# A change to a kernel

A Trainium2 kernel in raw Bass. Each change is traced through the code before it is run; then its result is given, and at the end why.

## The inputs

From the reference program:

~~~python
D_MODEL = 1024
BATCH = 1
SEQ = 128
DEPTH = 2
DEC_BATCH = 1
DEC_SEQ = 512
PAST_LEN = 128
GRID_W = 64
MIX_W = D_MODEL
N_HEADS = 4
QK_DIM = 64
V_DIM = 2 * QK_DIM
ATTN_W = N_HEADS * V_DIM
F_GROUPS = 4
F_CH = (MIX_W - ATTN_W) // F_GROUPS
FOURIER_W = F_GROUPS * F_CH
QK_W = N_HEADS * 2 * QK_DIM
IN_W = 2 * QK_W + ATTN_W + FOURIER_W
ROPE_THETA = 10000.0
Q_BLOCK = 128
D_FF = 2816
N_EXPERTS = 8
TOP_K = 2
D_FF_E = 1024
N_DENSE = (DEPTH + 1) // 2
N_MOE = DEPTH // 2
N_MOD = 6
EPS = 1e-6
kernel_name = "hybrid_diffattn_fnet_prefix_dit_step"
_drawn_inputs = setup_inputs
def setup_inputs(seed: int = 0) -> dict:
    key = jax.random.key(seed)
    ks = jax.random.split(key, 24)
    D = D_MODEL
    def nrm(k, shape, s):
        return jax.random.normal(k, shape, jnp.float32) * s
    return {
        "x_prompt": nrm(ks[0], (BATCH, SEQ, D), 1.0),
        "x_sample": nrm(ks[1], (DEC_BATCH, DEC_SEQ, D), 1.0),
        "cache_k": nrm(ks[2], (DEC_BATCH, DEPTH, PAST_LEN, N_HEADS, 2, QK_DIM), 1.0),
        "cache_v": nrm(ks[3], (DEC_BATCH, DEPTH, PAST_LEN, N_HEADS, V_DIM), 1.0),
        "c": nrm(ks[4], (DEC_BATCH, D), 1.0),
        "c_ctx": nrm(ks[5], (D,), 1.0),
        "g_attn_pre": 1.0 + nrm(ks[6], (DEPTH, D), 0.05),
        "g_attn_post": 1.0 + nrm(ks[7], (DEPTH, D), 0.05),
        "g_ffn_pre": 1.0 + nrm(ks[8], (DEPTH, D), 0.05),
        "g_ffn_post": 1.0 + nrm(ks[9], (DEPTH, D), 0.05),
        "w_ada": nrm(ks[10], (DEPTH, D, N_MOD * D), 0.5 * D ** -0.5),
        "b_ada": nrm(ks[11], (DEPTH, N_MOD * D), 0.01),
        "w_in": nrm(ks[12], (DEPTH, D, IN_W), D ** -0.5),
        "lam_params": nrm(ks[13], (DEPTH, 4, QK_DIM), 0.1),
        "g_subln": 1.0 + nrm(ks[14], (DEPTH, V_DIM), 0.05),
        "w_fnet": nrm(ks[15], (DEPTH, F_GROUPS, F_CH, F_CH), F_CH ** -0.5),
        "w_out": nrm(ks[16], (DEPTH, MIX_W, D), MIX_W ** -0.5),
        "w_gate": nrm(ks[17], (N_DENSE, D, D_FF), D ** -0.5),
        "w_up": nrm(ks[18], (N_DENSE, D, D_FF), D ** -0.5),
        "w_down": nrm(ks[19], (N_DENSE, D_FF, D), D_FF ** -0.5),
        "w_router": nrm(ks[20], (N_MOE, D, N_EXPERTS), D ** -0.5),
        "e_gate": nrm(ks[21], (N_MOE, N_EXPERTS, D, D_FF_E), D ** -0.5),
        "e_up": nrm(ks[22], (N_MOE, N_EXPERTS, D, D_FF_E), D ** -0.5),
        "e_down": nrm(ks[23], (N_MOE, N_EXPERTS, D_FF_E, D), D_FF_E ** -0.5),
    }
def setup_inputs(seed=0):
    import zlib
    import numpy as np
    out = dict(_drawn_inputs(seed))
    spreads = {}
    factors = {}
    for name, (base, spread) in spreads.items():
        noise = np.random.default_rng([zlib.crc32(name.encode()), seed]).standard_normal(out[name].shape)
        drawn = base * np.exp(spread * noise) if base else spread * noise
        out[name] = __import__('jax').numpy.asarray(drawn.astype(out[name].dtype))
    for name, factor in factors.items():
        out[name] = (out[name] * factor).astype(out[name].dtype)
    return out
~~~

## The kernel

This version passes the check below. Parts that the changes do not touch are left out, as marked.

~~~python
import math
from contextlib import ExitStack
import numpy as np
import concourse.bass as bass
from concourse import mybir
from concourse.alu_op_type import AluOpType as ALU
F32 = mybir.dt.float32
F32R = mybir.dt.float32r
U32 = mybir.dt.uint32
I32 = mybir.dt.int32
ACT = mybir.ActivationFunctionType
AX = mybir.AxisListType
D = 1024
KC = D // 128
L = 2
T_LAT, T_CTX, PAST = 512, 128, 128
T = T_LAT + T_CTX
NT = T // 128
# ... lines 19 to 22 left out
RING = 3
FIRST = 8
# ... lines 25 to 37 left out
ADA_STEPS = ((1, 1, 1, 1, 2), (1, 1, 1, 1, 0))
SH_A, SC_A, GT_A, SH_F, SC_F, GT_F = range(6)
V_BADA, V_GAPRE, V_GAPOST, V_GFPRE, V_GFPOST, V_C, V_CTX, V_SUB = 0, 48, 56, 64, 72, 80, 88, 96
def plan_units():
    units = [("ada", 0, u) for u in range(FIRST)]
# ... lines 43 to 57 left out
def stat_no(l, kind, t=0):
    if kind == "pre_a" and l == 0:
# ... lines 60 to 62 left out
    base = {"post_a": 6 + 21 * l, "pre_f": 6 + 21 * l, "post_f": 16 + 21 * l, "pre_a": 16}[kind]
# ... lines 64 to 68 left out
def stat_col(l, kind, t=0):
    return l * 40 + {"pre_a": 0, "sub": 20, "post_a": 5, "pre_f": 10, "post_f": 15}[kind] + t
# ... lines 71 to 85 left out
        before, k = self.total[b], self.per.get(b, 0) if self.i is not None else 0
# ... lines 87 to 89 left out
def build(nc, dram, out):
# ... lines 91 to 93 left out
    with ExitStack() as ctx:
# ... lines 95 to 104 left out
        x = sb("x", [128, NT, D])
# ... lines 106 to 108 left out
        y_h = at("y_h", [128, 2, D], F32R, x_off + 6144)
# ... lines 110 to 115 left out
        junk = at("junk", [128, NT, D], F32, act_off)
        o_all = at("o_all", [128, NT, H * V], F32, act_off + half_kc)
        probs = at("probs", [128, 2, 2, T], F32, act_off + 3 * half_kc)
        o_sq = at("o_sq", [128, NT, H * V], F32, act_off + 3 * half_kc)
        eacc = at("eacc", [128, NT, D], F32, act_off)
        xg = at("xg", [128, KC, 2, SLOTS], F32R, act_off + 20480)
        y_l = [at("y_l0", [128, D], F32R, act_off + 36864), at("y_l1", [128, D], F32R, x_off + 14336)]
# ... lines 123 to 132 left out
        aT = at("aT", [128, 2, T], F32, m_off + 45056)
# ... lines 134 to 140 left out
        acc = at("acc", [128, NT, D], F32, m_off + 25600)
        z = at("z", [128, NT, D], F32, m_off + 25600)
        ht_h = at("ht_h", [128, NT, D], F32R, m_off)
        ht_l = at("ht_l", [128, NT, D], F32R, m_off + 20480)
        junk2 = at("junk2", [128, NT, D], F32, m_off)
# ... lines 146 to 148 left out
        gate_bc = sb("gate_bc", [128, 2, D])
# ... lines 150 to 154 left out
        ident, rot, c128, s128 = (consts[:, 128 * i:128 * (i + 1)] for i in range(4))
# ... lines 156 to 163 left out
        vcol = sb("vcol", [128, L, 128])
        modc = sb("modc", [128, L, 48, 2])
        mulc = sb("mulc", [128, 2 * L, KC, 2])
# ... lines 167 to 213 left out
        x_wait = nc.dram_tensor("x_wait", (128, NT, D), F32, kind="Internal").ap()
        assert top[0] <= nc.sbuf_usable_end, top[0]
        ps = ctx.enter_context(nc.psum_tensor("ps", [128, 8 * BANK], F32))
        def bank(b, lo, hi):
            return ps[:, b * BANK + lo:b * BANK + hi]
# ... lines 219 to 224 left out
        bank_full = [sem(f"bank_full{b}") for b in range(8)]
        bank_free = [sem(f"bank_free{b}") for b in range(8)]
        params_landed, x_landed = sem("params_landed"), sem("x_landed")
# ... lines 228 to 232 left out
        arow_ready, mod_ready, mul_ready = sem("arow_ready"), sem("mod_ready"), sem("mul_ready")
        ssq_ready, rstd_ready = sem("ssq_ready"), sem("rstd_ready")
        z_ready = sem("z_ready")
        nrm_v_ready, nrm_h_ready, hn_ready = sem("nrm_v_ready"), sem("nrm_h_ready"), sem("hn_ready")
        q_out, k_out, f_out, v_out = sem("q_out"), sem("k_out"), sem("f_out"), sem("v_out")
        rope_ready = sem("rope_ready")
        nmax_ready, exp_ready, a_ready, aT_ready = sem("nmax_ready"), sem("exp_ready"), sem("a_ready"), sem("aT_ready")
# ... lines 240 to 256 left out
        dve_step = sem("dve_step")
# ... lines 258 to 261 left out
        def low_made(eng, n):
            if n < FIRST and n % 2 == 0:
# ... lines 264 to 267 left out
        def _(pe):
            mm = nc.tensor.matmul
            def fill(key, b):
                before = fills.next(key, b)
                if not (isinstance(before, int) and before == 0):
                    pe.wait_ge(bank_free[b], before)
# ... lines 274 to 286 left out
            def ada(n, b=7):
# ... lines 288 to 290 left out
                fill(("ada_row", l, u), b)
# ... lines 292 to 295 left out
                last.then_inc(bank_full[b], 1)
            def ada_turn(n, b=7):
                _, l, u = units[n]
                pe.wait_ge(arow_ready, l * 24 + u + 1)
                fill(("ada_col", l, u), b)
# ... lines 301 to 303 left out
                last.then_inc(bank_full[b], 1)
            def turn_norm(l, kind, product):
# ... lines 306 to 308 left out
                def turn(c):
                    b = 4 + 2 * (c % 2)
                    fill(("turn", m, c), b)
                    for t in range(NT):
                        last = nc.tensor.transpose(bank(b, t * 128, (t + 1) * 128), z[:, t, c * 128:(c + 1) * 128], ident)
                    last.then_inc(bank_full[b], 1)
# ... lines 315 to 323 left out
            def first_products(n, keys):
                def product(k):
                    if k == 0:
                        pe.wait_ge(wl_ready, n + 1)
                        fill(keys[0], 0)
                        fill(keys[1], 2)
                    for j, b in ((0, 0), (1, 2)):
# ... lines 331 to 333 left out
                        if k == KC - 1:
                            last.then_inc(bank_full[b], 1)
                return product
            def router_products(k):
                if k == 0:
                    fill(("router",), 0)
# ... lines 340 to 343 left out
                if k == KC - 1:
                    last.then_inc(bank_full[0], 1)
            def proj_in(l):
                for u in range(1, 6):
                    n = unit_no["in", l, u]
                    pe.wait_ge(wl_ready, n + 1)
                    for j in range(2):
                        c = 2 * u + j
                        b = 2 * (c % 4)
                        fill(("in", l, c), b)
                        three([bank(b, 0, HALF), bank(b + 1, 0, HALF)],
                              lambda w, k, j=j: w[:, k * COLS + j * 128:k * COLS + j * 128 + 128],
                              [(0, HALF), (HALF, T)], n % RING, range(KC)).then_inc(bank_full[b], 1)
                all_read()
                for c in range(2 * H):
                    pe.wait_ge(q_out if c % 2 == 0 else k_out, H * l + c // 2 + 1)
                    fill(("rot", l, c), c)
                    mm(bank(c, 0, T_LAT), rot, (qT if c % 2 == 0 else kT)[:, c // 2, 0:T_LAT],
                       start=True, stop=True).then_inc(bank_full[c], 1)
                for u in range(6, 8):
                    n = unit_no["in", l, u]
                    pe.wait_ge(wl_ready, n + 1)
                    for t in range(NT):
                        b = (5 * (u - 6) + t) % 8
                        fill(("val", l, u - 6, t), b)
                        for k in range(KC):
                            for i, (xp, w) in enumerate(((hn_h, wh), (hn_h, wl), (hn_l, wh))):
                                last = mm(bank(b, 0, COLS), xp[:, k, t * 128:(t + 1) * 128],
                                          w[n % RING][:, k * COLS:(k + 1) * COLS],
                                          start=(k == 0 and i == 0), stop=(k == KC - 1 and i == 2))
                        last.then_inc(bank_full[b], 1)
                all_read()
            def attention(l):
                n = unit_no["in", l, 7] + 1
                pe.wait_ge(v_out, 2 * NT * (l + 1))
# ... lines 379 to 394 stand in the diff
                                  start=(i == 0), stop=(i == len(tiles) - 1))
                    last.then_inc(bank_full[6], 1)
                for s, (h, t) in enumerate(steps):
                    pe.wait_ge(rope_ready, 2 * H * l + 2 * h + 2)
                    fill(("score", l, s), 0)
                    for m in range(2):
                        q = qT[64 * m:64 * m + 64, h, t * 128:(t + 1) * 128]
                        if t < 4:
                            for j in range(2):
                                last = mm(bank(2 * m + j, 0, HALF), q, kT[64 * m:64 * m + 64, h, j * HALF:(j + 1) * HALF],
                                          start=True, stop=True)
                        else:
                            last = mm(bank(2 * m, 0, T_CTX), q, kT[64 * m:64 * m + 64, h, T:T + T_CTX],
                                      start=True, stop=True)
                    last.then_inc(bank_full[0], 1)
                    if turn is not None:
# ... lines 411 to 425 stand in the diff
            def fourier(l):
                for i, m in enumerate((c128, s128)):
                    fill(("m12", l, i), i)
                    mm(bank(i, 0, 512), m, w_fn[:, :], start=True, stop=True).then_inc(bank_full[i], 1)
                pe.wait_ge(m12_ready, 2 * (l + 1))
                for t in range(NT):
                    for g2 in range(2):
                        b = 2 + (2 * t + g2) % 6
                        fill(("z", l, t, g2), b)
                        for g in (2 * g2, 2 * g2 + 1):
                            last = mm(bank(b, 256 * (g % 2), 256 * (g % 2) + 256), fT[:, g, t * 128:(t + 1) * 128],
                                      m12[:, g, :, :].rearrange("p a e -> p (a e)"), start=True, stop=True)
                        last.then_inc(bank_full[b], 1)
                all_read()
                pe.wait_ge(o_ready, 20 * (l + 1) + l + 1)
                for h in range(H):
                    b = 2 * h
                    fill(("sub", l, h), b)
                    for t in range(NT):
                        last = nc.tensor.transpose(bank(b, t * 128, (t + 1) * 128), o_all[:, t, h * V:(h + 1) * V], ident)
                    last.then_inc(bank_full[b], 1)
# ... lines 447 to 449 left out
                for i, name in enumerate(("cos", "sin")):
                    n = unit_no[name, l, 0]
                    pe.wait_ge(wl_ready, n + 1)
                    for g in range(G):
                        if i == 0:
                            fill(("mf", l, g), g)
# ... lines 456 to 461 left out
                        if i == 1:
                            last.then_inc(bank_full[g], 1)
                        elif g == G - 1:
                            last.then_inc(sums_used, 1)
                fill(("mfc", l), 4)
# ... lines 467 to 471 left out
                last.then_inc(bank_full[4], 1)
                all_read()
            def gate_rows(g):
                pe.wait_ge(gcol_ready, g + 1)
                for cond in range(2):
                    for hf in range(2):
                        b = 4 + 2 * cond + hf
                        fill(("gate_bc", g, cond, hf), b)
                        for c in range(4):
                            last = mm(bank(b, c * 128, (c + 1) * 128), gcol[:, 4 * hf + c, cond:cond + 1].broadcast_to([128, 128]),
                                      ident, start=True, stop=True)
                        last.then_inc(bank_full[b], 1)
            def proj_out(l):
                pe.wait_ge(mf_ready, 2 * G * (l + 1))
                pe.wait_ge(mxa_ready, H * (l + 1))
                for hf in range(2):
                    for kh in range(2):
                        n = unit_no["out", l, 2 * hf + kh]
                        pe.wait_ge(wl_ready, n + 1)
                        for t in range(NT):
                            b = (5 * hf + t) % 8
                            if kh == 0:
                                fill(("mix", l, hf, t), b)
# ... lines 495 to 500 left out
                            if kh == 1:
                                last.then_inc(bank_full[b], 1)
                            elif t == NT - 1:
                                last.then_inc(sums_used, 1)
            def hidden(l, key, n0, i, slots, k):
                for part, name in enumerate(("gate", "up")):
# ... lines 507 to 509 left out
                    for j in range(2):
                        b = 2 * j
                        fill((key, name, j), b)
                        three([bank(b, 0, HALF), bank(b + 1, 0, HALF)],
                              lambda w, kk, j=j: w[:, kk * COLS + j * 128:kk * COLS + j * 128 + 128],
                              [(0, HALF), (HALF, T)], slots[part], range(KC)).then_inc(bank_full[b], 1)
            def down(l, key, n, i, slot, k):
                pe.wait_ge(wl_ready, n + 1 + i * k)
                pe.wait_ge(hid_ready, 2 + (i * 2 if k else 2 * (N_BLK - 1)))
                for t in range(NT):
                    for hf in range(2):
                        r = 2 * t + hf
                        b = 4 + r % 4
                        fill((key, "down", r), b)
                        for f in range(2):
                            for j, (xp, w) in enumerate(((hid_h, wh), (hid_h, wl), (hid_l, wh))):
                                last = mm(bank(b, 0, 512), xp[:, f, t * 128:(t + 1) * 128],
                                          w[slot][:, f * D + hf * 512:f * D + hf * 512 + 512],
                                          start=(f == 0 and j == 0), stop=(f == 1 and j == 2))
                        last.then_inc(bank_full[b], 1)
# ... lines 530 to 541 left out
            def gather(key, chunks):
                for c in chunks:
                    b = c % 4
                    fill((key, "xg", c), b)
# ... lines 546 to 549 left out
                    last.then_inc(bank_full[b], 1)
            def experts():
                def turn_back(t):
                    for i, src in enumerate((hn_h, hn_l)):
                        b = 2 + 2 * ((2 * t + i) % 3)
                        fill(("ht", i, t), b)
                        for c in range(KC):
                            last = nc.tensor.transpose(bank(b, c * 128, (c + 1) * 128),
                                                       src[:, c, t * 128:(t + 1) * 128].bitcast(F32), ident)
                        last.then_inc(bank_full[b], 1)
                pe.wait_ge(lgT_ready, 1)
                fill(("logits",), 0)
                for t in range(NT):
                    last = nc.tensor.transpose(bank(0, t * E, (t + 1) * E), lgT[0:E, t * 128:(t + 1) * 128], ident[0:E, 0:E])
                last.then_inc(bank_full[0], 1)
# ... lines 565 to 569 left out
                fill(("pos",), 0)
                mm(bank(0, 0, NT * E), tri, sel[:, :, :].rearrange("p t e -> p (t e)"), start=True, stop=False)
                mm(bank(0, 0, NT * E), ones[:, :], csel[:, :, :].rearrange("p t e -> p (t e)"), start=False, stop=True)
                mm(bank(0, NT * E, (NT + 1) * E), ones[:, :], tsel[:, :], start=True, stop=True).then_inc(bank_full[0], 1)
# ... lines 574 to 576 left out
                def turn(i, tiles):
                    pe.wait_ge(xg_act, 4 + i * 4)
                    pe.wait_ge(xg_dve, 4 + i * 4)
                    for j, (kind, q) in enumerate(EXP_UNITS):
                        w_h, w_l = wh[(N_STATIC + j) % RING], wl[(N_STATIC + j) % RING]
                        pe.wait_ge(wl_ready, N_STATIC + j + 1 + i * N_EU)
                        if kind != "down":
                            b = 2 * (q % 2) + (kind == "up")
                            fill(("exp", kind, q), b)
# ... lines 586 to 591 left out
                            last.then_inc(bank_full[b], 1)
                        else:
                            pe.wait_ge(ehid_ready, q + 1 + i * EXP_BLK)
                            for st in range(tiles):
                                for hf in range(2):
                                    b = 4 + 2 * st + hf
                                    if q == 0:
                                        fill(("y", st, hf), b)
                                    for f in range(2):
                                        for p, (xp, w) in enumerate(((ehid_h, w_h), (ehid_h, w_l), (ehid_l, w_h))):
                                            last = mm(bank(b, 0, 512), xp[:, f, st * 128:(st + 1) * 128],
                                                      w[:, f * D + hf * 512:f * D + hf * 512 + 512],
                                                      start=(q == 0 and f == 0 and p == 0),
                                                      stop=(q == EXP_BLK - 1 and f == 1 and p == 2), skip_group_check=True)
                                    if q == EXP_BLK - 1:
                                        last.then_inc(bank_full[b], 1)
                            if q < EXP_BLK - 1:
                                last.then_inc(sums_used, 1)
                            elif tiles == 1:
                                for hf in range(2):
                                    fill(("y", 1, hf), 6 + hf)
                                    pe.nop().then_inc(bank_full[6 + hf], 1)
                        if j == 1:
                            for st, b in ((0, 2), (1, 3)):
                                fill(("pickT", st), b)
                                for t in range(4):
                                    last = nc.tensor.transpose(bank(b, t * 128, (t + 1) * 128),
                                                               pick[:, t, st * 128:(st + 1) * 128].bitcast(F32), ident)
                                last.then_inc(bank_full[b], 1)
                            fill(("pickT", 2), 4)
                            for st in range(2):
                                last = nc.tensor.transpose(bank(4, st * 128, (st + 1) * 128),
                                                           pick[:, 4, st * 128:(st + 1) * 128].bitcast(F32), ident)
                            last.then_inc(bank_full[4], 1)
                            fill(("gslot",), 5)
# ... lines 627 to 630 left out
                            last.then_inc(bank_full[5], 1)
# ... lines 632 to 637 left out
                    for r in range(2 * NT):
                        t, hf = divmod(r, 2)
                        fill(("scatter", r), r % 4)
                        for st in range(tiles):
                            for p, yy in enumerate((y_h[:, st, :], y_l[st][:, :])):
                                last = mm(bank(r % 4, 0, 512), pickT[:, st, t * 128:(t + 1) * 128],
                                          yy[:, hf * 512:(hf + 1) * 512],
                                          start=(st == 0 and p == 0), stop=(st == tiles - 1 and p == 1))
                        last.then_inc(bank_full[r % 4], 1)
# ... lines 647 to 660 left out
            fill(("lam",), 0)
            pe.wait_ge(lam_v, 1)
            mm(bank(0, 0, 2 * L), ones[0:64, :], lam2[:, :, :].rearrange("p l a -> p (l a)"),
               start=True, stop=True).then_inc(bank_full[0], 1)
            pe.wait_ge(cond_ready, 1)
            pe.wait_ge(dft_ready, 1)
            for u in range(FIRST):
# ... lines 668 to 670 left out
            ada_turn(FIRST - 1, 5)
            for l in range(L):
                turn_norm(l, "pre_a", first_products(unit_no["in", l, 0], [("in", l, 0), ("in", l, 1)]))
# ... lines 674 to 680 left out
        def full(eng, key, i=0, back=0):
            b, first, k = fills.named[key]
            first -= back * k
            eng.wait_ge(bank_full[b], first + i * k if k else first)
# ... lines 685 to 704 left out
        def _(sp):
            sp.dma_start(consts[:, :], dram["consts"]).then_inc(params_landed, 16)
            sp.dma_start(vcol[:, :, :], dram["vcol"]).then_inc(params_landed, 16)
            sp.dma_start(lamt[:, :, :], dram["lam"]).then_inc(params_landed, 16)
            sp.dma_start(w_rt[:, :, :], dram["w_router"]).then_inc(params_landed, 16)
            sp.dma_start(w_fn[:, :], dram["w_fnet"][0]).then_inc(params_landed, 16)
            def unit(n, i=0, k=0, slot=None):
                s = n % RING
                if k:
                    sp.wait_ge(wl_ready, n - RING + 1 + i * k)
                elif n >= RING:
                    low_made(sp, n - RING)
                src = dram["stream"][n] if not k else dram["stream"][bass.ds(n + i * k, 1)].rearrange("a p n -> p (a n)")
                sp.dma_start(raw[s][:, :], src).then_inc(raw_landed[s], 16)
            def expert(e, turn):
                for j in range(N_EU):
                    m = N_STATIC + j
# ... lines 722 to 728 stand in the diff
            for l in range(L):
                first = unit_no["in", l, 0]
                while n < first + RING + 1:
                    unit(n)
                    n += 1
                multiplied(sp, first)
                sp.dma_start(kT[:, :, T_LAT:T], dram["cache_k"][l]).then_inc(cache_landed, 16)
                sp.dma_start(vt[:, NT, :], dram["cache_v"][l]).then_inc(cache_landed, 16)
                ready = unit_no["in", l, 7] + 1
                while n < ready + RING:
                    unit(n)
                    n += 1
                sp.wait_ge(k_out, H * (l + 1))
                sp.wait_ge(v_out, 2 * NT * (l + 1))
                sp.dma_start(out["new_k"][l], kT[:, :, T:T + T_CTX]).then_inc(stored, 16)
# ... lines 744 to 750 left out
                while n < body:
# ... lines 752 to 759 left out
                while n <= last:
                    unit(n)
                    n += 1
            while n < N_STATIC:
# ... lines 764 to 778 left out
        def _(pool):
# ... lines 780 to 782 left out
            steps = [0]
# ... lines 784 to 787 left out
            def rsqrt(l, kind, width, no, count=1):
                c = stat_col(l, kind, no)
                pool.wait_ge(ssq_ready, stat_no(l, kind, no))
                nc.gpsimd.tensor_scalar(msq[:, c:c + count], ssq[:, c:c + count], 1.0 / width, EPS, ALU.mult, ALU.add).then_inc(pool_step, 1)
                steps[0] += 1
                pool.wait_ge(pool_step, steps[0])
                nc.gpsimd.tensor_tensor(rstd[:, c:c + count], msq[:, c:c + count], mhalf[:, 0:count], ALU.pow).then_inc(rstd_ready, 1)
            def two_norms(first, second):
                for t in range(NT + 1):
                    if t < NT:
                        rsqrt(*first, D, t)
                    if t:
                        rsqrt(*second, D, t - 1)
            n = 0
            def upto(n1):
                nonlocal n
                while n < n1:
                    split(n)
                    n += 1
            for l in range(L):
# ... lines 808 to 817 stand in the diff
                two_norms((l, "post_a"), (l, "pre_f"))
                if l == 0:
                    upto(unit_no["gate", l, 0] + 2)
                    full(pool, ("turn", 1, KC - 1))
                    nc.gpsimd.memset(acc[:, :, :], 0.0).then_inc(acc_zero, 1)
                if l == 0:
                    last = unit_no["down", l, N_BLK - 1]
                    trips = (last + 1 - n) // RING
                    with pool.Fori(0, trips) as i:
                        for j in range(RING):
                            split(n + j, i, RING)
                    n += trips * RING
                    upto(last + 2)
                else:
                    for j in range(RING):
                        split(n + j)
# ... lines 834 to 842 left out
                if l + 1 < L:
                    two_norms((l, "post_f"), (l + 1, "pre_a"))
                else:
                    for t in range(NT):
                        rsqrt(l, "post_f", D, t)
        @block.scalar
        def _(act):
# ... lines 850 to 852 left out
                act.wait_ge(raw_landed[s], 16 * (n // RING + 1) + i * (16 * (k // RING)))
                if not k and n >= RING:
                    multiplied(act, n - RING)
                nc.scalar.copy(wh[s][:, :], raw[s][:, :]).then_inc(wh_ready, 1)
            def square(l, kind, src, t, to):
                c = stat_col(l, kind, t)
                nc.scalar.activation(to[:, t, :], src[:, t, :], ACT.Square, accum_out=ssq[:, c:c + 1]).then_inc(ssq_ready, 1)
            def two_norms(first, second, to):
                r = 2 * first[0] + (first[1] == "post_f")
                for t in range(NT + 1):
                    if t < NT:
                        act.wait_ge(y_ready, NT * r + t + 1)
                        square(*first, acc, t, to)
                    if t:
                        act.wait_ge(x_ready, NT * r + t)
                        square(*second, x, t - 1, to)
            def norm_high(l, kind):
                m = 2 * l + (kind == "pre_f")
                sh = SH_A if kind == "pre_a" else SH_F
                for c in range(KC):
                    b = fills.named["turn", m, c][0]
                    full(act, ("turn", m, c))
                    if c >= 2:
                        act.wait_ge(hn_ready, KC * m + c - 1)
                    for cond, (lo, hi) in enumerate(((0, T_LAT), (T_LAT, T))):
                        nc.scalar.activation(nrm_v[:, c % 2, lo:hi], ps[:, b * BANK + lo:b * BANK + hi], ACT.Identity,
                                             bias=modc[:, l, sh * KC + c, cond:cond + 1], scale=mulc[:, m, c, cond:cond + 1]).then_inc(nrm_v_ready, 1)
                    act.wait_ge(nrm_v_ready, 2 * (KC * m + c + 1))
                    nc.scalar.copy(hn_h[:, c, :], nrm_v[:, c % 2, :]).then_inc(nrm_h_ready, 1)
                    act.nop().then_inc(bank_free[b], 1)
            n = 0
            def ahead(stage):
                nonlocal n
                while n < min(stage + RING, N_STATIC):
                    split(n)
                    n += 1
            act.wait_ge(params_landed, 80)
            cs = cond_s[:, :, :]
            vc = vcol[:, 0, V_C:V_C + 16].rearrange("p (a c) -> p c a", a=2)
            nc.scalar.activation(cs, vc, ACT.Silu).then_inc(cond_act, 1)
            act.wait_ge(cond_act, 1)
            nc.scalar.copy(cond_p[:, :, 0:2], cs).then_inc(cond_act, 1)
            nc.scalar.copy(dft_h[:, :], consts[:, 256:512]).then_inc(act_const, 1)
            nc.scalar.copy(rt_h[:, :, :], w_rt[:, :, :]).then_inc(act_const, 1)
            full(act, ("lam",))
# ... lines 898 to 904 stand in the diff
            for l in range(L):
                n_in = unit_no["in", l, 0]
                norm_high(l, "pre_a")
                for u in range(6):
                    ahead(n_in + u)
                    for j in range(2):
                        c = 2 * u + j
                        if c < 4:
                            full(act, ("in", l, c))
                            nc.scalar.copy(qT[:, c, :].rearrange("p (a n) -> p a n", a=2), pair(2 * (c % 4))).then_inc(q_out, 1)
                            act.wait_ge(q_out, H * l + c + 1)
                            act.nop().then_inc(bank_free[2 * (c % 4)], 1)
                        if c >= 8:
                            full(act, ("in", l, c))
                            nc.scalar.copy(fT[:, c - 8, :].rearrange("p (a n) -> p a n", a=2), pair(2 * (c % 4))).then_inc(f_out, 1)
# ... lines 920 to 924 left out
                def turned(s):
                    full(act, ("aT", l, s))
                    w = T if s % NT < 4 else 128
                    nc.scalar.copy(aT[:, s % 2, 0:w], bank(4, 0, w)).then_inc(aT_ready, 1)
                    act.wait_ge(aT_ready, 20 * l + s + 1)
                    act.nop().then_inc(bank_free[4], 1)
                for s in range(H * NT):
# ... lines 932 to 935 left out
                    for m in range(2):
                        src = pair(2 * m) if t < 4 else bank(2 * m, 0, T_CTX)
                        dst = probs[:, s % 2, m, 0:T].rearrange("p (a n) -> p a n", a=2) if t < 4 else probs[:, s % 2, m, 0:T_CTX]
                        if s >= 2 and m == 0:
                            full(act, ("aT", l, s - 2))
# ... lines 941 to 944 left out
                    for _ in range(ADA_STEPS[l][t]):
# ... lines 946 to 1003 left out
                two_norms((l, "post_f"), (l + 1, "pre_a"), junk)
# ... lines 1005 to 1012 left out
            for t in range(NT):
                for i, ht in enumerate((ht_h, ht_l)):
                    full(act, ("ht", i, t))
                    b = fills.named["ht", i, t][0]
                    nc.scalar.copy(ht[:, t, :], ps[:, b * BANK:b * BANK + D]).then_inc(ht_ready, 1)
# ... lines 1018 to 1074 left out
        def _(dve):
            v = nc.vector
            chain = [0]
            def link(ins):
                chain[0] += 1
                ins.then_inc(dve_step, 1)
                dve.wait_ge(dve_step, chain[0])
            def ada_row(l, u):
                full(dve, ("ada_row", l, u))
                b = fills.named["ada_row", l, u][0]
                v.tensor_copy(arow[:, :], ps[0:4, b * BANK:b * BANK + COLS]).then_inc(arow_ready, 1)
                dve.wait_ge(arow_ready, 24 * l + u + 1)
                dve.nop().then_inc(bank_free[b], 1)
            def ada_col(l, u):
                full(dve, ("ada_col", l, u))
                b = fills.named["ada_col", l, u][0]
                v.tensor_tensor(modc[:, l, 2 * u:2 * u + 2, :], bank(b, 0, 4).rearrange("p (j a) -> p j a", j=2),
                                vcol[:, l, V_BADA + 2 * u:V_BADA + 2 * u + 2].unsqueeze(2).broadcast_to([128, 2, 2]),
                                ALU.add).then_inc(mod_ready, 1)
                dve.wait_ge(mod_ready, 24 * l + u + 1)
                dve.nop().then_inc(bank_free[b], 1)
            def modulation(l, kind):
                m = 2 * l + (kind == "pre_f")
                sc, vg = (SC_A, V_GAPRE) if kind == "pre_a" else (SC_F, V_GFPRE)
                link(v.tensor_scalar(mulc[:, m, :, :], modc[:, l, sc * KC:(sc + 1) * KC, :], 1.0, None, ALU.add))
                link(v.tensor_tensor(mulc[:, m, :, :], mulc[:, m, :, :],
                                     vcol[:, l, vg:vg + KC].unsqueeze(2).broadcast_to([128, KC, 2]), ALU.mult))
            def normalise(l, kind, t):
                dve.wait_ge(rstd_ready, stat_no(l, kind, t))
                c = stat_col(l, kind, t)
                v.tensor_scalar(z[:, t, :], x[:, t, :], rstd[:, c:c + 1], None, ALU.mult).then_inc(z_ready, 1)
            def norm_low(l, kind):
                m = 2 * l + (kind == "pre_f")
                for c in range(KC):
                    dve.wait_ge(nrm_h_ready, KC * m + c + 1)
                    v.tensor_tensor(hn_l[:, c, :], nrm_v[:, c % 2, :], hn_h[:, c, :].bitcast(F32), ALU.subtract).then_inc(hn_ready, 1)
            def tail(first, second, produce):
                r = 2 * first[0] + (first[1] == "post_f")
                for t in range(NT + 2):
                    if t < NT:
                        produce(t)
                    if 1 <= t <= NT:
                        residual(*first, t - 1)
                    if t >= 2:
                        normalise(*second, t - 2)
            def attention(l):
                col = None
                todo = [(0, u) for u in range(8, 24)] + [(1, u) for u in range(8)] if l == 0 else [(1, u) for u in range(8, 24)]
                def drain_o(s):
                    h, t = divmod(s, NT)
                    full(dve, ("o", l, s))
                    v.tensor_copy(o_all[:, t, h * V:(h + 1) * V], bank(6, 0, V)).then_inc(o_ready, 1)
                    dve.wait_ge(o_ready, 21 * l + s + 1)
                    dve.nop().then_inc(bank_free[6], 1)
                for s in range(H * NT):
                    t = s % NT
                    w = T if t < 4 else T_CTX
                    full(dve, ("score", l, s))
                    if t < 4:
                        src = ps[:, 0:4 * BANK].rearrange("p (m a n) -> p m a n", m=2, a=2)[:, :, :, 0:HALF]
                        link(v.tensor_reduce(smx[:, :], src, AX.XY, ALU.max))
                    else:
                        src = ps[:, 0:4 * BANK].rearrange("p (m n) -> p m n", m=2)[:, :, 0:T_CTX]
                        link(v.tensor_reduce(smx[:, :], src, AX.X, ALU.max))
                    v.tensor_scalar(nmx[:, :], smx[:, :], -SCALE, None, ALU.mult).then_inc(nmax_ready, 1)
# ... lines 1140 to 1147 stand in the diff
                    p0, p1 = probs[:, s % 2, 0, 0:w], probs[:, s % 2, 1, 0:w]
                    link(v.tensor_scalar(p0, p0, rsum[:, 0:1], None, ALU.mult))
                    v.scalar_tensor_tensor(out=p0, in0=p1, scalar=rneg[:, 0:1], in1=p0, op0=ALU.mult, op1=ALU.add).then_inc(a_ready, 1)
                    for a in range(ADA_STEPS[l][t]):
                        if a:
# ... lines 1153 to 1158 stand in the diff
                drain_o(H * NT - 1)
            def fourier(l):
                for i in range(2):
                    if i == 0 and l == 1:
                        dve.wait_ge(params_landed, 96)
                    full(dve, ("m12", l, i))
                    v.tensor_scalar(m12[:, :, i, :], bank(i, 0, 512).rearrange("p (g e) -> p g e", g=G),
                                    1.0 if i == 0 else -1.0, None, ALU.mult).then_inc(m12_ready, 1)
                    dve.wait_ge(m12_ready, 2 * l + i + 1)
                    dve.nop().then_inc(bank_free[i], 1)
                gate_column(2 * l)
                link(v.tensor_tensor(o_sq[:, :, :], o_all[:, :, :], o_all[:, :, :], ALU.mult))
                c = stat_col(l, "sub")
                v.tensor_reduce(ssq[:, c:c + 20], o_sq[:, :, :].rearrange("p t (h e) -> p (t h) e", h=H), AX.X, ALU.add).then_inc(ssq_ready, 1)
                dve.wait_ge(ssq_ready, stat_no(l, "sub"))
# ... lines 1174 to 1183 left out
                v.tensor_tensor(o3, o3, rstd[:, c:c + 20].unsqueeze(2).broadcast_to([128, 20, V]), ALU.mult).then_inc(o_ready, 1)
# ... lines 1185 to 1187 left out
                for h in range(H):
# ... lines 1189 to 1191 left out
                    v.tensor_scalar(sub_v[:, h % 2, :], bank(2 * h, 0, T), gsub[:, l:l + 1], None, ALU.mult).then_inc(sub_v_ready, 1)
# ... lines 1193 to 1209 left out
            def gate_column(g):
                l, f = divmod(g, 2)
                vec, gain = ((GT_A, V_GAPOST), (GT_F, V_GFPOST))[f]
                v.tensor_tensor(gcol[:, :, :], modc[:, l, vec * KC:(vec + 1) * KC, :],
                                vcol[:, l, gain:gain + KC].unsqueeze(2).broadcast_to([128, KC, 2]), ALU.mult).then_inc(gcol_ready, 1)
# ... lines 1215 to 1222 left out
            def residual(l, kind, t):
# ... lines 1224 to 1227 left out
                link(v.scalar_tensor_tensor(out=y[:, t, :], in0=y[:, t, :], scalar=rstd[:, c:c + 1],
                                            in1=gate_bc[:, 0 if t < 4 else 1, :], op0=ALU.mult, op1=ALU.mult))
                v.tensor_tensor(x[:, t, :], x[:, t, :], y[:, t, :], ALU.add).then_inc(x_ready, 1)
            def products(l, key, i, k):
                for j in range(2):
                    full(dve, (key, "up", j), i)
                    view = sg[:, j, :].rearrange("p (a n) -> p a n", a=2)
                    v.tensor_tensor(view, view, pair(2 * j), ALU.mult).then_inc(hv_ready, 1)
# ... lines 1236 to 1248 left out
            def route():
# ... lines 1250 to 1261 left out
                io = iota8.unsqueeze(1).broadcast_to([128, NT, E])
                link(v.tensor_tensor(sel[:, :, :], io, idxf[:, :, 0:1].broadcast_to([128, NT, E]), ALU.is_equal))
                link(v.tensor_tensor(gsel[:, :, :], io, idxf[:, :, 1:2].broadcast_to([128, NT, E]), ALU.is_equal))
# ... lines 1265 to 1267 left out
                link(v.tensor_tensor(g12[:, :, 1], g12[:, :, 0], gexp[:, :], ALU.mult))
                link(v.tensor_tensor(gates[:, :, :], sel[:, :, :], g12[:, :, 0:1].broadcast_to([128, NT, E]), ALU.mult))
                link(v.tensor_tensor(pos[:, :, :], gsel[:, :, :], g12[:, :, 1:2].broadcast_to([128, NT, E]), ALU.mult))
# ... lines 1271 to 1281 left out
                link(v.tensor_tensor(pos[:, :, :], pos[:, :, :], sel[:, :, :], ALU.mult))
# ... lines 1283 to 1292 left out
                link(v.tensor_scalar(trips_f[:, 0:1], trips_f[:, 1:2], float(E), None, ALU.mult))
# ... lines 1294 to 1312 left out
            def experts():
# ... lines 1314 to 1318 left out
                with dve.Fori(0, trips) as i:
                    for q in range(EXP_BLK):
# ... lines 1321 to 1323 left out
                        v.tensor_tensor(sg2, sg2, bank(2 * (q % 2) + 1, 0, 2 * SLOTS), ALU.mult).then_inc(ehv_ready, 1)
# ... lines 1325 to 1350 left out
                    for st in range(2):
                        for hf in range(2):
# ... lines 1353 to 1355 left out
                            v.scalar_tensor_tensor(out=y_l[st][:, hf * 512:(hf + 1) * 512], in0=bank(b, 0, 512), scalar=gslot[:, st:st + 1],
                                                   in1=y_h[:, st, hf * 512:(hf + 1) * 512].bitcast(F32), op0=ALU.mult, op1=ALU.subtract).then_inc(yl_ready, 1)
# ... lines 1358 to 1369 left out
            lt = lamt[:, :, :].rearrange("p l (a b) -> p l a b", a=2)
            v.tensor_tensor(lam2[:, :, :], lt[:, :, :, 0], lt[:, :, :, 1], ALU.mult).then_inc(lam_v, 1)
            dve.wait_ge(cond_act, 2)
            v.tensor_tensor(cond_p[:, :, 2:4], cond_s[:, :, :], cond_p[:, :, 0:2].bitcast(F32), ALU.subtract).then_inc(cond_ready, 1)
            dve.wait_ge(act_const, 2)
            v.tensor_tensor(dft_l[:, :], consts[:, 256:512], dft_h[:, :].bitcast(F32), ALU.subtract).then_inc(dft_ready, 1)
            v.tensor_tensor(rt_l[:, :, :], w_rt[:, :, :], rt_h[:, :, :].bitcast(F32), ALU.subtract).then_inc(dft_ready, 1)
            dve.wait_ge(bank_free[0], 1)
            link(v.tensor_tensor(nlam[:, :], lame[:, :, 1], lame[:, :, 0], ALU.subtract))
            for l in range(L):
                lam_init = 0.8 - 0.6 * math.exp(-0.3 * l)
                link(v.tensor_scalar(nlam[:, l:l + 1], nlam[:, l:l + 1], -lam_init, None, ALU.add))
                link(v.tensor_scalar(gsub[:, l:l + 1], vcol[:, l, V_SUB:V_SUB + 1], 1.0 - lam_init, None, ALU.mult))
            def low_first(n):
                dve.wait_ge(wh_ready, n + 1)
                v.tensor_tensor(wl[n % RING][:, :], raw[n % RING][:, :], wh[n % RING][:, :].bitcast(F32), ALU.subtract).then_inc(wl_first, 1)
# ... lines 1386 to 1399 stand in the diff
                    b = 2 * (c % 4)
                    full(dve, ("in", l, c))
                    v.tensor_copy(kT[:, c - 4, 0:HALF], bank(b, 0, HALF)).then_inc(dve_step, 1)
                    v.tensor_copy(kT[:, c - 4, HALF:T_LAT], bank(b + 1, 0, T_LAT - HALF)).then_inc(dve_step, 1)
                    chain[0] += 2
                    dve.wait_ge(dve_step, chain[0])
                    v.tensor_copy(kT[:, c - 4, T:T + T_CTX], bank(b + 1, T_LAT - HALF, HALF)).then_inc(k_out, 1)
                    dve.wait_ge(k_out, H * l + c - 3)
                    dve.nop().then_inc(bank_free[b], 1)
                for c in range(2 * H):
                    full(dve, ("rot", l, c))
                    a = (qT if c % 2 == 0 else kT)[:, c // 2, 0:T_LAT]
                    link(v.tensor_tensor(rope_t[:, :], bank(c, 0, T_LAT), sin_r, ALU.mult))
                    dve.nop().then_inc(bank_free[c], 1)
                    link(v.tensor_tensor(a, a, cos_r, ALU.mult))
                    v.tensor_tensor(a, a, rope_t[:, :], ALU.add).then_inc(rope_ready, 1)
# ... lines 1416 to 1457 left out
                modulation(l + 1, "pre_a")
# ... lines 1459 to 1464 left out
                tail((l, "post_f"), (l + 1, "pre_a"), summed)
# ... lines 1466 to 1495 left out
def kernel(x_prompt, x_sample, cache_k, cache_v, c, c_ctx, g_attn_pre, g_attn_post, g_ffn_pre, g_ffn_post,
# ... lines 1497 to 1534 left out
    arrays = {
        "stream": stream,
        "consts": consts,
        "vcol": vrows.transpose(2, 0, 1),
        "x": x_all.reshape(NT, 128, D).transpose(1, 0, 2),
# ... lines 1540 to 1548 left out
    shapes = {"y": (128, NT, D), "new_k": (L, 128, H, T_CTX), "new_v": (L, 128, H * V)}
# ... lines 1550 to 1552 left out
    y = A(r["y"]).transpose(1, 0, 2).reshape(T, D)
# ... lines 1554 to 1557 left out
~~~

## The check

Each version is built for the chip and then run in the instruction-level simulator with its race detector on. The run must end, and the outputs must be finite and agree with the reference within bounds. A version can fail by a data race, a semaphore race, a deadlock, NaN or inf, wrong values, a read of memory that it has not written, or a refusal by the build. The simulator fills memory that was never written with NaN and refuses most reads of bytes that still belong to an earlier tile.

## Change 1, to the kernel above

~~~diff
--- before.py
+++ after.py
@@ -379,16 +379,18 @@
                 pe.wait_ge(cache_landed, 32 * (l + 1))
                 steps = [(h, t) for h in range(H) for t in range(NT)]
                 turn = None
+                def turn_probs(s):
+                    no = 20 * l + s
+                    tiles = 5 if s % NT < 4 else 1
+                    pe.wait_ge(a_ready, no + 1)
+                    fill(("aT", l, s), 4)
+                    for i in range(tiles):
+                        last = nc.tensor.transpose(bank(4, i * 128, (i + 1) * 128), probs[:, s % 2, 0, i * 128:(i + 1) * 128], ident)
+                    last.then_inc(bank_full[4], 1)
                 def values(s):
                     h, t = steps[s]
-                    no = 20 * l + s
                     tiles = [0, 1, 2, 3, 5] if t < 4 else [4]
-                    pe.wait_ge(a_ready, no + 1)
-                    fill(("aT", l, s), 4)
-                    for i in range(len(tiles)):
-                        last = nc.tensor.transpose(bank(4, i * 128, (i + 1) * 128), probs[:, s % 2, 0, i * 128:(i + 1) * 128], ident)
-                    last.then_inc(bank_full[4], 1)
-                    pe.wait_ge(aT_ready, no + 1)
+                    pe.wait_ge(aT_ready, 20 * l + s + 1)
                     fill(("o", l, s), 6)
                     for i, kt in enumerate(tiles):
                         last = mm(bank(6, 0, V), aT[:, s % 2, i * 128:(i + 1) * 128], vt[:, kt, h * V:(h + 1) * V],
@@ -411,15 +413,20 @@
                         ada_turn(turn)
                         turn = None
                     if s:
-                        values(s - 1)
+                        turn_probs(s - 1)
                     for a in range(ADA_STEPS[l][t]):
                         if a:
                             ada_turn(n - 1)
                         ada(n)
                         turn = n
                         n += 1
+                        if s and a == 0:
+                            values(s - 1)
+                    if s and ADA_STEPS[l][t] == 0:
+                        values(s - 1)
                 if turn is not None:
                     ada_turn(turn)
+                turn_probs(len(steps) - 1)
                 values(len(steps) - 1)
                 assert n == unit_no["cos", l, 0], (l, n, unit_no["cos", l, 0])
                 all_read()
@@ -722,7 +729,7 @@
                     sp.wait_ge(wl_ready, m - RING + 1 + turn * N_EU)
                     sp.dma_start(raw[m % RING][:, :], dram["stream"][bass.ds(m + e * N_EU, 1)].rearrange("a p n -> p (a n)")).then_inc(raw_landed[m % RING], 16)
             n = 0
-            while n < RING:
+            while n < 2 * RING:
                 unit(n)
                 n += 1
             sp.dma_start(x[:, :, :], dram["x"]).then_inc(x_landed, 16)
@@ -808,10 +815,9 @@
                 if l == 0:
                     for n in range(1, FIRST, 2):
                         split(n, count=2)
-                        if n == 3:
-                            for t in range(NT):
-                                rsqrt(0, "pre_a", D, t)
                     n = FIRST
+                    for t in range(NT):
+                        rsqrt(0, "pre_a", D, t)
                 upto(unit_no["cos", l, 0] + 2)
                 rsqrt(l, "sub", V, 0, 20)
                 upto(min(unit_no["gate", l, 0] + 1, N_STATIC))
@@ -898,7 +904,7 @@
             free(nc.scalar.activation(lame[:, :, :].rearrange("p l a -> p (l a)"), bank(0, 0, 2 * L), ACT.Exp), ("lam",))
             for u in range(FIRST):
                 ahead(u)
-                if u == 1:
+                if u == 5:
                     act.wait_ge(x_landed, 16)
                     for t in range(NT):
                         square(0, "pre_a", x, t, junk)
@@ -1140,8 +1146,6 @@
                     if col:
                         ada_col(*col)
                         col = None
-                    if s:
-                        drain_o(s - 1)
                     dve.wait_ge(exp_ready, 40 * l + 2 * s + 2)
                     link(v.reciprocal(rsum[:, :], ssum[:, :]))
                     link(v.tensor_scalar(rneg[:, :], rsum[:, 1:2], nlam[:, l:l + 1], None, ALU.mult))
@@ -1153,6 +1157,10 @@
                             ada_col(*col)
                         col = todo.pop(0)
                         ada_row(*col)
+                        if s and a == 0:
+                            drain_o(s - 1)
+                    if s and ADA_STEPS[l][t] == 0:
+                        drain_o(s - 1)
                 assert not todo
                 if col:
                     ada_col(*col)
@@ -1386,14 +1394,15 @@
             low_first(0)
             low_first(2)
             for u in range(FIRST):
+                if u == FIRST - 1:
+                    dve.wait_ge(x_landed, 16)
+                    for t in range(NT):
+                        normalise(0, "pre_a", t)
                 ada_row(0, u)
                 if u % 2 and u + 3 < FIRST:
                     low_first(u + 3)
                 ada_col(0, u)
             modulation(0, "pre_a")
-            dve.wait_ge(x_landed, 16)
-            for t in range(NT):
-                normalise(0, "pre_a", t)
             for l in range(L):
                 norm_low(l, "pre_a")
                 for c in range(4, 8):
~~~

### Trace

1. The hunks, in order.
   - PE `attention`: `values` is split. `turn_probs(s)` (probs to bank 4, waits `a_ready`) runs first, one `ada(n)` (bank 7) may follow, then `values` (waits `aT_ready`, bank 6).
   - PE loop: `turn_probs(s-1)`, first `ada`, `values(s-1)`. If `ADA_STEPS` is 0, `values` comes straight after. The tail gets both calls.
   - SP: 6 units instead of 3 go out before the `x` DMA (`raw_landed`, `x_landed`).
   - Pool: the five `rsqrt(0,"pre_a",t)` move from after `split(3)` to after `split(7)` (`ssq_ready`, `rstd_ready`).
   - ACT: the five squares of `x` into `junk` move from u=1 to u=5.
   - DVE `attention`: `drain_o(s-1)` moves from before the `exp_ready` wait to after the first `ada_row`, or to the end of the step.
   - DVE prologue: the five `normalise(0,"pre_a",t)` (write `z`, increment `z_ready`) move from after `modulation(0,"pre_a")` to before `ada_row(0,7)`.

2. Can PE and DVE block each other in attention? Take l=0, s=1, one ada.
   - PE: score 1, `ada_turn`, `turn_probs(0)`, `ada(n)`, `values(0)`.
   - DVE: score 1, nmax, `ada_col`, exp wait, `a_ready`, `ada_row`, `drain_o(0)`.
   - `ada(n)` needs bank 7, released by `ada_col`, which DVE reaches before its exp wait. `ada_row` needs only `ada(n)`, and `drain_o(0)` needs `values(0)`, which is next on PE.
   - At s=4 in layer 0 (two adas), PE runs ada, values(3), `ada_turn(n-1)`, ada. DVE runs row, drain(3), col, row, in the same order.
   - At s=4 in layer 1 (zero adas), PE issues `values(3)` directly and DVE drains at the step's end.
   - Last: PE does `ada_turn`, `turn_probs(19)`, `values(19)`. DVE does `ada_col`, `drain_o(19)`.
   No cycle appears on these two queues.

3. Is `aT[:, s % 2]` overwritten early? ACT's `turned(s)` waits for `full(act, ("aT", l, s))`. That transpose is issued in step s+1, while `values(s-2)` was issued in step s-1. The Trainium skill's page on TensorE says matmuls start and complete in program order, so `bank_full[4]` for s follows the reads of s-2. `probs` keeps its guard, `full(act, ("aT", l, s - 2))`, and PE reaches `turn_probs(s-2)` in step s-1. Both reuses are covered.

4. Bank 6: `fill(("o", l, s), 6)` needs the release by `drain_o(s-1)`, which DVE makes in step s. PE reaches `values(s)` in step s+1. `o_ready` still takes 21*l+s+1 in the same order, and the per-bank fill order on 4, 6 and 7 is unchanged.

5. SP: do units 3, 4 and 5 need anything that now waits for `x`? They call `low_made` for 0, 1 and 2. Units 0 and 2 come from `low_first(0)` and `low_first(2)`, unit 1 from Pool's first `split`. ACT no longer waits for `x` until u=5. Unit 7 needs low 4, from `low_first(4)` after `ada_row(0,1)`. Nothing there waits on `x_landed`.

6. ACT and Pool: `ahead(5)` splits units up to 7 and precedes the squares, so Pool's `split(7)` does not depend on them. The rsqrts follow with `ssq_ready` counts as before. DVE at u=7 waits for `rstd_ready`; `low_first(6)` was already issued at u=3. PE's `ada(7)` takes wl 7 from Pool, not from that normalise. The prologue does not lock on the printed lines; lines 668 to 670 are left out.

7. What did the old place of `normalise` order? `modulation` writes `mulc[:, 0, :, :]` with two ops, each inside `link`. `link` increments only `dve_step` and makes only DVE wait. ACT's `norm_high` reads that buffer: `scale=mulc[:, m, c, cond:cond + 1]`. Its waits are `full(act, ("turn", m, c))` and, for c >= 2, `hn_ready`. Before the change the chain was modulation, link wait on DVE, normalise, `z_ready`, PE transposes of `z`, `bank_full[4]`, ACT. The `z_ready` increments came after the `mulc` writes.

8. After the change, DVE runs normalise 0 to 4, `ada_row(0,7)`, `ada_col(0,7)`, `modulation(0,"pre_a")`, `norm_low`. The fifth `z_ready` fires before modulation has been issued. PE does `ada_turn(FIRST - 1, 5)`, which waits for `arow_ready` 8, and then `turn_norm`. Its transposes into banks 4 and 5 need `z`, `ident` and free banks.

9. Could a bank release close it? A 640-column turn at bank 4 spills into bank 5, used by the last ada turn. If the fill also covers that use, it waits for the `dve.nop()` in `ada_col(0,7)`. That nop stands before modulation in DVE's queue, so it proves `modc` written, not `mulc`. No later release by DVE precedes turn c=0.

10. Could `mul_ready` close it? The semaphore exists, but the whole body of `modulation` is printed and does not increment it, and neither does anything printed after the call and before `norm_low`. `norm_high` is printed in full and has no such wait. Between ACT's prologue and `norm_high(l, "pre_a")` only `ahead` and the squares stand. Lines 306 to 308 of `turn_norm` are left out, but a PE wait would need an increment on or after the second `mulc` write, and the printed DVE path has only `link`'s `dve_step` there, for which no printed PE or ACT line waits. `norm_low` gives `hn_ready` only after `nrm_h_ready`, i.e. after ACT has already read `mulc` for c=0.

11. Shift operand: `modc[:, 0, 0..7, :]` comes from ada units 0 to 3, whose `ada_col` each waits for `mod_ready` before normalise. That read stays ordered. Only `mulc` for m=0 has lost its edge. For other norms the printed lines keep `modulation(l + 1, "pre_a")` ahead of `tail`, which normalises.

12. Which failure is met first? ACT's first activation needs five PE transposes, while DVE needs two small ops after `ada_col`. The write may well land first in time, giving right values, but no semaphore orders write and read. Were ACT earlier, it would read unwritten `mulc`. With the detector on, the missing edge exists on every schedule. The attention reordering looks sound; the forecast is a data race on `mulc[:, 0]` between DVE's `modulation` and ACT's `norm_high(0, "pre_a")`.

Verdict before the run: it fails with a data race (chance of passing: 6 in 100).

### Result

The version failed with a data race.

~~~text
RaceCondition: Single-core race (core 0)
READ(mulc_104) without proper synchronization with prior op WRITE(mulc_104) which is DVE instruction #36, but this READ is only synchronized with DVE instructions through #34.
Prior Instruction I-9948 : DVE TensorTensor wait:S[dve_step]>=6 out=[dt.float32@mulc_104_set:[[64, 128], [1, 16]]] in=[dt.float32@mulc_104_set:[[64, 128], [1, 16]], dt.float32@vcol_102_set+48:[[256, 128], [1, 8], [0, 2]]] op=AluOpType.mult  update:S[dve_step]++1
Current Instruction I-8363 : ACT Activation wait:S[bank_full4]>=1 out=[dt.float32@nrm_v_84_set:[[1280, 128], [1, 512]]] in=[dt.float32@ps_set+2048:[[4096, 128], [1, 512]], dt.float32@modc_103_set:[[192, 128], [1, 1]], dt.float32@mulc_104_set:[[64, 128], [1, 1]], 0] func=ActivationFunctionType.Identity  update:S[nrm_v_ready]++1
~~~

## Trying a fix

Steps 7 to 10 found this: DVE #36 is `modulation`'s second `link` op, `dve_step` 7, while ACT's `bank_full4` wait covers DVE only through #34. The repair must put one `z_ready` increment after it; only the last `normalise` need move back, which also puts it behind `ada_col(0, 7)`.

~~~diff
--- before.py
+++ after.py
@@ -1397,5 +1397,5 @@
                 if u == FIRST - 1:
                     dve.wait_ge(x_landed, 16)
-                    for t in range(NT):
+                    for t in range(NT - 1):
                         normalise(0, "pre_a", t)
                 ada_row(0, u)
@@ -1404,4 +1404,5 @@
                 ada_col(0, u)
             modulation(0, "pre_a")
+            normalise(0, "pre_a", NT - 1)
             for l in range(L):
                 norm_low(l, "pre_a")
~~~

Each turn needs tile 4 of `z`, so its `bank_full` increment now follows the fifth `z_ready`, issued after the wait on both `mulc` writes. The count stays five, in the same order. No lock is added: `ada_col(0, 7)` needs only `ada_turn(7)`, which PE issues before `turn_norm`. The main risk is a second fault in the reordered attention, whose ACT lines are partly left out; steps 2 to 4 make that less likely. Chance of passing: 85 in 100.

The patched version passed the check.

The run confirms that the detector accepts the order restored by the last `normalise`; the patched version was not run on a chip. The patch cures the fault, since the `mulc` writes again precede the fifth `z_ready`. The word "must" in the try is too strict: an increment after both writes, on any semaphore that ACT waits for before it reads `mulc`, would also restore the edge. The forecast's `z_ready` wait on PE is a left-out line. Given up: tile 4's `normalise` ahead of `ada_row(0, 7)`. The attention and load hunks passed only together, so none is proven alone.

## Why change 1 failed

The deciding rule comes from the Trainium skill's overview: engines run in parallel, synchronise only through semaphores, and unsynchronised access is a real hazard. Before the change, all five `z_ready` increments followed the `mulc` writes, so the path through PE's transposes protected ACT's read. A chip could read stale `mulc`; ACT must still wait for five transposes while DVE needs two short ops, so a wrong value may be rare (not run).

The trace in hindsight. The forecast was right, and by the true cause. Steps 7 and 8 decided it; steps 9 and 10 ruled out the bank release and `mul_ready`. Recounted: `arow_ready` 8, units up to 7 from `ahead(5)`, low 4 for unit 7, shift columns from units 0 to 3. Step 2's closing `ada_turn` and `ada_col` hold for layer 0 only: layer 1 ends on a step without an ada, so `turn` and `col` are `None` there and both are skipped.

Step 9's fill over bank 5 and step 10's remark on `turn_norm` rest on left-out lines. The message settles the second doubt: no hidden edge covers the second `mulc` write. Step 11 leaves the `pre_f` modulation unseen. Step 7's list of the waits in `norm_high` omits `nrm_v_ready`, which ACT's own activations increment there, so it orders nothing against DVE's `modulation`. For the attention reordering, the patched version keeps those lines and passes, which settles the simulator only.

To carry over. When a producer's block is moved earlier on its queue, list every other read or write that its semaphore increment used to follow and no longer does. For each conflicting access on another engine, such as ACT's read of `mulc` here, find a wait, or a chain of waits through other engines, that still orders the two.
